# A change to a kernel

A Trainium2 kernel in raw Bass. Each change is traced through the code before it is run; then its result is given, and at the end why.

## The inputs

From the reference program:

~~~python
D_MODEL = 1024
BATCH = 1
SEQ = 512
DEPTH = 2
CHUNK = 64
N_A_LAYERS = DEPTH // 2
N_B_LAYERS = DEPTH - N_A_LAYERS
A_WIDTH = 2 * D_MODEL
A_GROUP_LEN = 128
A_HEAD_CH = 128
A_HEADS = A_WIDTH // A_HEAD_CH
B_HEAD_DIM = 64
B_HEADS = D_MODEL // B_HEAD_DIM
B_WIDTH = B_HEADS * B_HEAD_DIM
B_PREV_CHUNKS = 8
B_BAND = (B_PREV_CHUNKS + 1) * CHUNK
B_LEFT_PAD = B_PREV_CHUNKS * CHUNK
REL_CLIP = 256
N_REL = 2 * REL_CLIP + 1
EPS = 1e-6
NEG_INF = -1e30
DEPTH_2 = 1
HG_HEADS = 8
HG_DIM = 128
HG_WIDTH = HG_HEADS * HG_DIM
HG_CHUNK = 32
MLA_HEADS = 8
QK_NOPE = 128
QK_ROPE = 64
QK_DIM = QK_NOPE + QK_ROPE
V_DIM = 128
Q_LORA = 3 * D_MODEL // 8
KV_LORA = D_MODEL // 4
MLA_WIDTH = MLA_HEADS * V_DIM
Q_BLOCK = 128
ROPE_THETA = 10000.0
N_BRANCH = 2
IN_SPLITS = (HG_WIDTH, HG_WIDTH, HG_WIDTH, HG_WIDTH,
             Q_LORA, KV_LORA, QK_ROPE, MLA_WIDTH,
             N_BRANCH * D_MODEL)
IN_COLS = sum(IN_SPLITS)
_drawn_inputs = setup_inputs
def setup_inputs(seed=0):
    out = dict(first_inputs(seed))
    for name, value in second_inputs(seed + 1).items():
        if name != "x":
            out[name + "_2"] = value
    return out
def setup_inputs(seed=0):
    import zlib
    import numpy as np
    out = dict(_drawn_inputs(seed))
    spreads = {}
    factors = {'a_norm_g': 3.305,
     'a_ln_g': 8.0,
     'a_ln_b': 8.0,
     'kv_norm_g': 8.0,
     'b_norm_g': 8.0,
     'final_norm_g': 2.71,
     'norm_g_2': 5.962,
     'b_gate_2': 8.0,
     'lb_logits_2': 8.0,
     'hg_norm_g_2': 28.646,
     'q_a_g_2': 8.0,
     'kv_a_g_2': 8.0,
     'final_norm_g_2': 7.745}
    for name, (base, spread) in spreads.items():
        noise = np.random.default_rng([zlib.crc32(name.encode()), seed]).standard_normal(out[name].shape)
        drawn = base * np.exp(spread * noise) if base else spread * noise
        out[name] = __import__('jax').numpy.asarray(drawn.astype(out[name].dtype))
    for name, factor in factors.items():
        out[name] = (out[name] * factor).astype(out[name].dtype)
    return out
~~~

## The kernel

This version passes the check below. Parts that the changes do not touch are left out, as marked.

~~~python
from contextlib import ExitStack
import numpy as np
import concourse.bass as bass
from concourse import mybir
F32 = mybir.dt.float32
F32R = mybir.dt.float32r
U32 = mybir.dt.uint32
ALU = mybir.AluOpType
ACT = mybir.ActivationFunctionType
P = 128
S = 512
D = 1024
KT = D // P
TT = S // P
AW = 2048
AH = AW // P
# ... lines 17 to 82 left out
class Steps:
    def __init__(self, sem, names, rounds=1, prime=0):
        self.sem, self.names, self.rounds, self.prime = sem, list(names), rounds, prime
        self.n, self.next = len(self.names), 0
        assert len(set(self.names)) == self.n
    def did(self, name):
        assert self.names[self.next % self.n] == name, (name, self.names[self.next % self.n])
        self.next += 1
        return self.sem
    def at(self, name, r=0):
        return (r + self.prime) * self.n + (self.names.index(name) + 1)
    def all(self):
        return (self.rounds + self.prime) * self.n
def build(nc, xt, w, vecs, ws, bs, relx, fins, consts, masks_hg, masks_ml, xs, rel_tab, tk, out):
    ctx = ExitStack()
    with ctx:
# ... lines 99 to 125 left out
        rt2 = sb("rt2", [P, 8, TT], F32)
# ... lines 127 to 136 left out
        with ExitStack() as scope:
# ... lines 138 to 140 left out
            diag = sb("diag", [P, 2, S], F32, scope)
# ... lines 142 to 169 left out
        with ExitStack() as scope:
# ... lines 171 to 174 left out
            hf = sb("hf", [P, S], F32, scope)
# ... lines 176 to 182 left out
            hq = sb("hq", [P, S], F32, scope)
# ... lines 184 to 201 left out
        def av_at(q, half, t, side):
            return av[q][:, 4 * half:4 * half + 4, t, BD * side:BD * (side + 1)]
        hv = [u[:, 0:KT, :].rearrange("p h (t v) -> p h t v", v=P) for u in (yhi, ylo)]
# ... lines 205 to 233 left out
        banks = ctx.enter_context(nc.psum_tensor("banks", [P, 8 * S], F32))
        bank = [banks[:, i * S:(i + 1) * S] for i in range(8)]
# ... lines 236 to 248 left out
        def steps(name, names, rounds=1, prime=0):
            s = Steps(sem(name), names, rounds, prime)
            all_steps.append(s)
            return s
        def numbered(name, n):
            return [f"{name}{i}" for i in range(n)]
        proP = steps("pro_pe", ["tok", "wide"])
        proA = steps("pro_act", [f"{n}{t}" for j in range(TT) for n in ("hi", "sq") for t in (2 * j, 2 * j + 1)]
                     + ["exp", "tok", "wide"])
        pieces = [f"{n}{t}" for j in range(TT) for n in ("lo", "acc") for t in (2 * j, 2 * j + 1)]
        pieces.remove("acc0")
        proV = steps("pro_dve", pieces + ["max", "sub0", "sub1", "mean", "inv", "sum", "lbinv", "low", "high", "minus",
                                          "diag"])
        n0 = (None, steps("n0_act", numbered("hi", KT)),
              steps("n0_dve", ["full0"]
                    + [name for k in range(1, KT) for name in (f"full{k}", f"lo{k - 1}")] + [f"lo{KT - 1}"]))
        nbP = steps("nb_pe", ["tok", "wide"])
        nbA = steps("nb_act", ["root"] + numbered("hi", 2 * KT))
# ... lines 267 to 275 stand in the diff
        vV = steps("v_dve", numbered("stats", TT), 4)
        vaA = steps("va_act", ["root"])
        vaV = steps("va_dve", ["mask", "ones", "aggr", "eps", "inv", "shift"])
        uzP = steps("uz_pe", ["rows", "mix0", "mix1"], 8, prime=1)
        uzA = steps("uz_act", ["vhi", "whi", "u0", "u1", "mixed0", "mixed1", "z0", "z1"], 8, prime=1)
        uzV = steps("uz_dve", ["norm", "vlo", "wlo", "bb"] + [f"{n}{q}" for q in range(2)
                    for n in ("affine", "shift", "gate", "y", "yhi", "ylo")], 8, prime=1)
        w1A = steps("w1_act", ["sq", "hi"], KT)
        w1V = steps("w1_dve", ["x", "acc", "lo"], KT)
        avP = steps("av_pe", numbered("v", TT - 1), 2)
        avA = steps("av_act", numbered("hi", TT), 2)
        avV = steps("av_dve", numbered("lo", TT), 2)
# ... lines 288 to 298 left out
        hvP = steps("hv_pe", numbered("v", TT - 1), 2)
        hvA = steps("hv_act", numbered("hi", TT), 2)
        hvV = steps("hv_dve", numbered("lo", TT), 2)
# ... lines 302 to 304 left out
        htP = steps("ht_pe", ["kt", "diag", "cross", "u", "o"], HH)
        htA = steps("ht_act", ["z", "kthi", "shi", "sthi"], HH)
        htV = steps("ht_dve", ["ktlo", "diag", "near", "mid", "far", "slo", "st1", "st2", "st3", "stlo"], HH)
        hoP = steps("ho_pe", ["ms"], HH)
        hoA = steps("ho_act", ["sq", "sqhi", "ln", "root"], HH)
# ... lines 310 to 312 left out
        dnP = steps("dn_pe", ["tok", "wide"])
        dnA = steps("dn_act", numbered("sq", QL + KL) + ["kp", "root", "wide0", "wide1"] + numbered("hi", QL + KL))
        dnV = steps("dn_dve", ["q1", "q2", "k1"] + ["turn"] + numbered("cross", 4) + ["sum", "mean", "inv", "kplo", "diag"]
                    + ["full0"] + [name for t in range(1, QL + KL) for name in (f"full{t}", f"lo{t - 1}")]
# ... lines 317 to 322 left out
        mrV = steps("mr_dve", ["turn"] + numbered("cross", 4) + ["sum", "lo0", "lo1"], MH // 2)
# ... lines 324 to 336 left out
        w3P = steps("w3_pe", numbered("g", KT))
        w3A = steps("w3_act", numbered("sq", TT)
                    + [name for t in range(TT) for name in (f"sq{TT + t}", f"root{t}", f"low{t}")])
# ... lines 340 to 351 left out
        def f32(ap):
            return ap.bitcast(F32)
        def parts(slab):
            if slab in RING:
                return whi[:, RING[slab] % 4, :], wlo[:, RING[slab] % 4, :]
            tiles = slice(2 * slab[1], 2 * slab[1] + 2)
            return [u[:, tiles, :].rearrange("p k n -> p (k n)") for u in (yhi, ylo)]
# ... lines 359 to 362 left out
        def _(sp):
# ... lines 364 to 367 left out
            for n in range(NSLAB):
# ... lines 369 to 377 left out
                for q in range(2):
                    if n == AT["av", 2]:
                        sp.wait_ge(st_rel, 16)
                        sp.wait_ge(atM.sem, atM.all())
# ... lines 382 to 405 left out
        def _(pool):
            pool.wait_ge(first_hi, 1)
            nc.gpsimd.tensor_tensor(wlo[:, 0, 0:S], raw[:, 0, 0:S], f32(whi[:, 0, 0:S]), ALU.subtract).then_inc(first_lo, 1)
            for n in range(NSLAB):
# ... lines 410 to 412 left out
                nc.gpsimd.tensor_tensor(lo[:, begin:width], raw[:, n % 2, begin:width], f32(hi[:, begin:width]),
                                        ALU.subtract).then_inc(lo_done, 1)
        @block.tensor
        def _(pe):
# ... lines 417 to 421 left out
            def slab(name, i, dst, rhs, first=True, last=True, between=None, tiles=None, offset=0, heads=None,
                     ks=range(KT)):
                hi, lo = parts((name, i))
                pe.wait_ge(lo_done, LD[name, i] + 1)
                for k in ks:
                    if tiles:
                        pe.wait_ge(tiles.sem, tiles.at(f"lo{offset + k}"))
                    if heads:
                        pe.wait_ge(heads.sem, heads.at("ylo", k))
                    a = [t[:, k * P:(k + 1) * P] for t in (hi, lo)]
                    b = [t[:, k, :] for t in rhs]
                    done = mm3(dst[:, :], a, b, first and k == 0, last and k == KT - 1)
                    if k == KT - 1:
                        done.then_inc(slab_used, 1)
                    if between:
                        between(k)
            h = (hhi, hlo)
            y_lower = (yhi[:, 0:KT, :], ylo[:, 0:KT, :])
            y_upper = (yhi[:, KT:AH, :], ylo[:, KT:AH, :])
# ... lines 441 to 447 left out
            def token_wide():
                pe.wait_ge(proV.sem, proV.at("diag"))
                pe.wait_ge(vA.sem, vA.at(f"gelu{TT - 1}", 0))
                nc.tensor.matmul(bank[3], ones, r0[:, 1, :], start=True, stop=True).then_inc(proP.did("wide"), 1)
# ... lines 452 to 487 left out
                                pe.wait_ge(proA.sem, proA.at("wide"))
# ... lines 489 to 544 left out
            def at_values(half):
                for j in range(4):
                    n = AT["av", 4 * half + j]
                    pe.wait_ge(lo_done, n + 1)
                    for k, t in slab_pairs(j):
                        if t == 0:
                            if half == 0:
                                pe.wait_ge(w1V.sem, w1V.at("lo", k))
# ... lines 553 to 569 left out
                        if half == 0 and k == 1 and t == TT - 1:
                            pe.wait_ge(nbV.sem, nbV.at("diag"))
                            nc.tensor.matmul(bank[3], ones, adiag, start=True, stop=True).then_inc(nbP.did("wide"), 1)
# ... lines 573 to 628 left out
            pe.wait_ge(auV.sem, auV.all())
# ... lines 630 to 635 left out
            def values(half):
                for j in range(4):
                    n = AT["hv", 4 * half + j]
                    pe.wait_ge(lo_done, n + 1)
                    for k, t in slab_pairs(j):
                        if half == 0 and t == 0:
                            pe.wait_ge(w2V.sem, w2V.at(f"lo{k}"))
                        if half == 1 and k == 0:
                            pe.wait_ge(hvV.sem, hvV.at(f"lo{t}", 0))
# ... lines 645 to 649 left out
                        if half == 0 and k == KT - 2 and t == 0:
                            pe.wait_ge(n2V.sem, n2V.at("diag"))
                            nc.tensor.matmul(bank[3], ones, diag[:, 0, :], start=True,
                                             stop=True).then_inc(n2P.did("wide"), 1)
# ... lines 654 to 656 left out
            def token_sums(t):
                if t == 0:
                    pe.wait_ge(w2V.sem, w2V.all())
# ... lines 660 to 662 left out
                if t == TT - 1:
                    tok.then_inc(n2P.did("tok"), 1)
# ... lines 665 to 672 left out
            def hg_diagonal(s, t):
                if t == 0:
                    pe.wait_ge(hpV.sem, hpV.at("qlo", s))
                    if s >= 1:
                        pe.wait_ge(htV.sem, htV.at("diag", s - 1))
                cols = slice(t * P, (t + 1) * P)
                last = mm3(bank[5][:, cols], [u[:, cols] for u in hks], [u[:, t, 0:P] for u in hqxs], True, True)
                if t == TT - 1:
                    last.then_inc(htP.did("diag"), 1)
            def hg_cross(s, t):
# ... lines 683 to 687 left out
                cols = slice(t * P, (t + 1) * P)
# ... lines 689 to 710 left out
            def hg_updates(s, k):
# ... lines 712 to 718 left out
                last = mm3(bank[4][:, t * P:(t + 1) * P], [u[:, t, :] for u in hkts], [u[:, s, t, :] for u in hv], True,
# ... lines 720 to 722 left out
            def hg_outputs(s, k):
# ... lines 724 to 726 left out
                cols = slice(t * P, (t + 1) * P)
# ... lines 728 to 731 left out
                last = mm3(bank[3][:, cols], [u[:, s, t, :] for u in hv], [u[:, cols] for u in hss], True, t == 0)
# ... lines 733 to 738 left out
                if t == TT - 1:
                    last.then_inc(htP.did("o"), 1)
            for r in range(HH):
                s = r - 1
                scores, updates, outputs = (lambda k: hg_scores(r, k), lambda k: hg_updates(s, k),
                                            lambda k: hg_outputs(s, k))
                if s < 0:
                    scores = updates = outputs = None
                if r >= 1:
# ... lines 748 to 757 stand in the diff
                if r == 0:
                    values(1)
                if r == 0:
                    pe.wait_ge(n2V.sem, n2V.all())
                if r >= 1:
                    pe.wait_ge(htA.sem, htA.at("z", s))
                if r >= 2:
                    pe.wait_ge(hoA.sem, hoA.at("ln", r - 2))
                slab("hz", r, bank[2], h, between=outputs)
            s = HH - 1
            pe.wait_ge(hpA.sem, hpA.at("q", s))
            slab("dn", 0, bank[1], h, between=lambda k: hg_scores(HH, k))
            pe.wait_ge(hpA.sem, hpA.at("f", s))
            slab("dn", 1, bank[0], h, between=lambda k: hg_updates(s, k))
# ... lines 772 to 775 left out
            slab("dn", 2, bank[2], h, between=lambda k: hg_outputs(s, k))
# ... lines 777 to 815 left out
            def ml_attended(s):
                pe.wait_ge(mtV.sem, mtV.at("plo", s))
                pe.wait_ge(mvV.sem, mvV.at("lo1", s // 2))
                cols = slice((s % 2) * P, (s % 2 + 1) * P)
# ... lines 820 to 823 left out
            def ml_values(p):
# ... lines 825 to 828 left out
                for t in range(TT):
                    cols = slice(t * P, (t + 1) * P)
# ... lines 831 to 835 left out
            def ml_scores(r):
                pe.wait_ge(mpV.sem, mpV.at("klo", r))
                pe.wait_ge(mrV.sem, mrV.at("lo1", r // 2))
                for t, (b, c) in enumerate([(5, QW[2]), (6, 0), (5, 0), (4, 0)]):
                    cols, keys, to = slice(t * P, (t + 1) * P), slice(0, QW[t]), bank[b][:, c:c + QW[t]]
# ... lines 841 to 851 left out
            pe.wait_ge(mzA.sem, mzA.all())
            slab("g0", 0, bank[7], h)
            pe.wait_ge(dnV.sem, dnV.at("diag"))
            for g, b in enumerate((6, 3)):
                wide = nc.tensor.matmul(bank[b], ones, ddiag[:, g, :], start=True, stop=True)
            wide.then_inc(dnP.did("wide"), 1)
            pe.wait_ge(mcA.sem, mcA.at("gate", 0))
            pe.wait_ge(hoV.sem, hoV.all())
            slab("pa", 0, bank[7], y_lower)
            for r in range(MH):
# ... lines 862 to 864 left out
                if r == 1:
                    pe.wait_ge(dnV.sem, dnV.all())
# ... lines 867 to 890 left out
            def residual_turned(g):
                if g == 0:
                    pe.wait_ge(ld_x3, 16)
                    pe.wait_ge(mtV.sem, mtV.all())
# ... lines 895 to 900 left out
            pe.wait_ge(mvV.sem, mvV.all())
# ... lines 902 to 918 left out
                        pe.wait_ge(mgV.sem, mgV.at("lo", k))
# ... lines 920 to 923 left out
            pe.wait_ge(mgA.sem, mgA.all())
# ... lines 925 to 928 left out
            pe.wait_ge(x3V.sem, x3V.all())
# ... lines 930 to 932 left out
        def _(act):
# ... lines 934 to 951 left out
            def used(name, i):
                act.wait_ge(slab_used, AT[name, i] + 1)
            act.wait_ge(ld_vec, 16)
            for j in range(TT):
                if j:
                    cut()
                for t in (2 * j, 2 * j + 1):
# ... lines 959 to 963 left out
                    if t == 0:
                        act.wait_ge(ld_first, 16)
                        nc.scalar.activation(whi[:, 0, 0:S], raw[:, 0, 0:S], ACT.Copy).then_inc(first_hi, 1)
# ... lines 967 to 972 left out
            for r in range(4):
                for j in range(4):
                    if r or j:
                        cut()
                    if r == 1 and j == 1:
                        act.wait_ge(proP.sem, proP.at("wide"))
                        nc.scalar.activation(r0[:, 0, :], bank[3], ACT.Copy).then_inc(proA.did("wide"), 1)
                    k = 4 * r + j - 6
                    if 0 <= k < KT:
                        act.wait_ge(n0[2].sem, n0[2].at(f"full{k}"))
                        nc.scalar.activation(hhi[:, k, :], full0[:, k % 3, :], ACT.Copy).then_inc(n0[1].did(f"hi{k}"), 1)
# ... lines 984 to 1000 left out
            nc.scalar.activation(rstd[:, 2, :], rstd[:, 1, :], ACT.Sqrt).then_inc(vaA.did("root"), 1)
            for i in range(0, 8):
# ... lines 1003 to 1005 left out
                nc.scalar.activation(vhi[:, :, :], vraw[:, :, bass.ds(i * 2 * P, 2 * P)],
                                     ACT.Copy).then_inc(uzA.did("vhi"), 1)
                act.wait_ge(ld_wt, 32 * i + 32)
                nc.scalar.activation(wts[:, :, 0, :], wt[:, :, :], ACT.Copy).then_inc(uzA.did("whi"), 1)
# ... lines 1010 to 1027 left out
            act.wait_ge(uzV.sem, uzV.all())
            act.dma_start(x[:, :, :], xt).then_inc(ld_x1, 16)
            for m in range(KT):
# ... lines 1031 to 1036 left out
                nc.scalar.activation(hhi[:, m, :], x[:, m, :], ACT.Copy, scale=col("kv_g", m)).then_inc(w1A.did("hi"), 1)
            def at_values(half):
                for t in range(TT):
                    if t < TT - 1:
                        act.wait_ge(avP.sem, avP.at(f"v{t}", half))
# ... lines 1042 to 1048 left out
            def keys(i):
# ... lines 1050 to 1052 left out
                nc.scalar.activation(khi[:, :], bank[0], ACT.Copy).then_inc(akA.did("khi"), 1)
            def queries(i):
                used("aq", i)
                nc.scalar.activation(qhi[:, :], bank[1], ACT.Copy, scale=BD ** -0.5).then_inc(akA.did("qhi"), 1)
            def turned(i):
                for q in range(2):
                    act.wait_ge(auP.sem, auP.at(f"t{q}", i))
                    nc.scalar.activation(phi[:, q, :], banks[:, AB[q]:AB[q] + SW], ACT.Copy).then_inc(auA.did(f"phi{q}"), 1)
            def lower_terms(i):
                for q in (1, 0):
                    to, of = slice(BD * q, BD * (q + 1)), slice(BD * (1 - q), BD * (2 - q))
# ... lines 1064 to 1066 left out
                    nc.scalar.activation(ao[to, :], bank[AO[i][q]][of, :], ACT.Copy).then_inc(auA.did(f"low{q}"), 1)
            def weights_of(i):
# ... lines 1069 to 1076 left out
                used("az", i)
# ... lines 1078 to 1082 left out
            nc.scalar.activation(rt1[:, 2, :], rt1[:, 1, :], ACT.Sqrt).then_inc(nbA.did("root"), 1)
            cut()
            for k in range(2 * KT):
# ... lines 1086 to 1089 left out
                act.wait_ge(nbV.sem, nbV.at(f"full{k}"))
                to = yhi[:, k, :]
                nc.scalar.activation(to, nfull[:, k % 3, :], ACT.Copy).then_inc(nbA.did(f"hi{k}"), 1)
# ... lines 1093 to 1111 left out
            for m in range(KT):
                cut()
                act.wait_ge(w2V.sem, w2V.at(f"x{m}"))
                nc.scalar.activation(yhi[:, KT + m, :], x[:, m, :], ACT.Copy,
# ... lines 1116 to 1123 left out
            def hg_values(half):
                for t in range(TT):
                    if t < TT - 1:
                        act.wait_ge(hvP.sem, hvP.at(f"v{t}", half))
                    else:
                        used("hv", 4 * half + 3)
                    nc.scalar.activation(hv[0][:, 4 * half:4 * half + 4, t, :],
                                         bank[4 + t].rearrange("p (h v) -> p h v", v=P), ACT.Copy,
                                         scale=rt2[:, 6, t:t + 1]).then_inc(hvA.did(f"hi{t}"), 1)
            cut()
            act.wait_ge(w2V.sem, w2V.at(f"x{KT - 1}"))
            act.dma_start(xs, x[:, :, :]).then_inc(st_x, 16)
# ... lines 1136 to 1148 stand in the diff
                act.wait_ge(htP.sem, htP.at("o", u))
                nc.scalar.activation(ho[:, 0, :], bank[3], ACT.Square).then_inc(hoA.did("sq"), 1)
                act.wait_ge(hoA.sem, hoA.at("sq", u))
                act.wait_ge(hpV.sem, hpV.at("k", min(u + 1, HH - 1)))
                nc.scalar.activation(hsqhi[:, :], ho[:, 0, :], ACT.Copy).then_inc(hoA.did("sqhi"), 1)
            def hg_root(u):
                act.wait_ge(hoP.sem, hoP.at("ms", u))
                nc.scalar.activation(ho[:, 1, :], sum_bank(u), ACT.Ln, bias=eps, scale=1.0 / P).then_inc(hoA.did("ln"), 1)
                act.wait_ge(hoA.sem, hoA.at("ln", u))
                nc.scalar.activation(ho[:, 1, :], ho[:, 1, :], ACT.Exp, scale=-0.5).then_inc(hoA.did("root"), 1)
            def hg_silu_z(s):
                used("hz", s)
# ... lines 1161 to 1163 left out
            def ml_silu_z(u):
                used("mz", u)
                nc.scalar.activation(mzg[:, u, :], bank[7], ACT.Silu).then_inc(mzA.did("z"), 1)
            def hg_keys(s):
                act.wait_ge(htP.sem, htP.at("kt", s))
                if s >= 1:
                    act.wait_ge(htP.sem, htP.at("u", s - 1))
                nc.scalar.activation(hkts[0][:, :, :], bank[4][:, 0:3 * P].rearrange("p (t d) -> p t d", d=P),
                                     ACT.Copy).then_inc(htA.did("kthi"), 1)
            def hg_scores(s):
                act.wait_ge(htV.sem, htV.at("far", s))
                if s >= 1:
                    act.wait_ge(htP.sem, htP.at("o", s - 1))
                nc.scalar.activation(hss[0][:, :], hs[:, :], ACT.Copy).then_inc(htA.did("shi"), 1)
            def hg_states(s):
# ... lines 1179 to 1191 stand in the diff
                act.wait_ge(hpA.sem, hpA.at("f", r))
                nc.scalar.activation(hf[:, :], he[:, :], ACT.Ln, bias=lb[:, 2, r:r + 1],
                                     scale=lb[:, 3, r:r + 1]).then_inc(hpA.did("log"), 1)
            def hg_decays(r):
                act.wait_ge(hpV.sem, hpV.at("b", r))
                nc.scalar.activation(heb[:, :], hb[:, :], ACT.Exp).then_inc(hpA.did("eb"), 1)
                nc.scalar.activation(hen[:, :], hb[:, :], ACT.Exp, scale=-1.0).then_inc(hpA.did("en"), 1)
                act.wait_ge(hpV.sem, hpV.at("rest", r))
                nc.scalar.activation(hd[:, :], hd[:, :], ACT.Exp).then_inc(hpA.did("ed"), 1)
                act.wait_ge(hpV.sem, hpV.at("four", r))
                nc.scalar.activation(hfac[:, :, 1:11], hx[:, :, 1:11], ACT.Exp).then_inc(hpA.did("fac"), 1)
            def hg_halves(r):
# ... lines 1204 to 1206 left out
                nc.scalar.activation(hks[0][:, :], hen[:, :], ACT.Copy).then_inc(hpA.did("khi"), 1)
                act.wait_ge(hpV.sem, hpV.at("kout", r))
                nc.scalar.activation(hkos[0][:, :], hd[:, :], ACT.Copy).then_inc(hpA.did("kohi"), 1)
                act.wait_ge(hpV.sem, hpV.at("three", r))
                nc.scalar.activation(hqxs[0][:, :, :], hqx[:, :, :], ACT.Copy).then_inc(hpA.did("qhi"), 1)
                act.wait_ge(hpV.sem, hpV.at("qb", r))
                nc.scalar.activation(hqbs[0][:, r % 2, :, :], hqb[:, :, :], ACT.Copy).then_inc(hpA.did("qbhi"), 1)
            act.dma_start(hm[:, :], masks_hg).then_inc(ld_hm, 16)
            for r in range(HH + 1):
# ... lines 1216 to 1227 left out
                if r == 0:
# ... lines 1229 to 1237 left out
                    hg_values(1)
# ... lines 1239 to 1262 left out
            for t, b in enumerate(DN_BANK):
                used("dn", t)
# ... lines 1265 to 1268 left out
            nc.scalar.activation(mkp[:, 0, :], mt1[:, 0, :], ACT.Copy).then_inc(dnA.did("kp"), 1)
            act.wait_ge(dnV.sem, dnV.at("inv"))
            nc.scalar.activation(rt3[:, 2, :, :], rt3[:, 1, :, :], ACT.Sqrt).then_inc(dnA.did("root"), 1)
# ... lines 1272 to 1281 left out
                    act.wait_ge(mgV.sem, mgV.at("lo", m - 2))
# ... lines 1283 to 1292 left out
            act.wait_ge(dnP.sem, dnP.at("wide"))
            for g, b in enumerate((6, 3)):
                nc.scalar.activation(wides[:, g, :], bank[b], ACT.Copy).then_inc(dnA.did(f"wide{g}"), 1)
            for t in range(QL + KL):
                act.wait_ge(dnV.sem, dnV.at(f"full{t}"))
                nc.scalar.activation(lhi[:, t, :], dsq[:, t, :], ACT.Copy).then_inc(dnA.did(f"hi{t}"), 1)
            cut()
            act.wait_ge(dnV.sem, dnV.all())
            for r in range(MH):
# ... lines 1302 to 1305 left out
                nc.scalar.activation(mq[:, 0, :], bank[0], ACT.Copy).then_inc(mpA.did("qhi"), 1)
                cut()
                used("qk", r)
                nc.scalar.activation(mk[:, 0, :], bank[2], ACT.Copy).then_inc(mpA.did("khi"), 1)
                if r >= 1:
                    ml_probabilities(r - 1)
                if even:
                    act.wait_ge(mrV.sem, mrV.at("sum", p))
                    for q in range(2):
                        rows = slice(ROPE * q, ROPE * (q + 1))
                        nc.scalar.activation(mqp[rows, q, :], mt1[rows, 0, :], ACT.Copy).then_inc(mrA.did(f"hi{q}"), 1)
# ... lines 1317 to 1322 left out
                if even:
# ... lines 1324 to 1326 left out
                    for b in range(2):
                        nc.scalar.activation(mv2[:, 0, 2 * b:2 * b + 2, :], bank[b].rearrange("p (t v) -> p t v", t=2),
                                             ACT.Copy).then_inc(mvA.did(f"hi{b}"), 1)
# ... lines 1330 to 1339 left out
            act.wait_ge(mtP.sem, mtP.all())
# ... lines 1341 to 1343 left out
            for m in range(KT):
                act.wait_ge(mgV.sem, mgV.at("sum", m))
                nc.scalar.activation(mgh[:, m, :], mcg[:, m % 2, :], ACT.Copy).then_inc(mhA.did("hi"), 1)
# ... lines 1347 to 1352 left out
            for at, (g, t) in enumerate(GROUPS):
# ... lines 1354 to 1359 left out
                if g == 1:
                    act.wait_ge(w3V.sem, w3V.at(f"inv{t}"))
                    nc.scalar.activation(rt1[:, 2, t:t + 1], rt1[:, 1, t:t + 1], ACT.Sqrt).then_inc(w3A.did(f"root{t}"), 1)
                    act.wait_ge(w3A.sem, w3A.at(f"root{t}"))
# ... lines 1364 to 1368 left out
        def _(dve):
# ... lines 1370 to 1373 left out
            def used(name, i):
                dve.wait_ge(slab_used, AT[name, i] + 1)
# ... lines 1376 to 1423 left out
            dve.wait_ge(proA.sem, proA.at("wide"))
# ... lines 1425 to 1446 left out
            dve.wait_ge(vaA.sem, vaA.at("root"))
# ... lines 1448 to 1450 left out
            for i in range(0, 8):
# ... lines 1452 to 1458 left out
                V.tensor_tensor(vlo[:, :, :], vraw[:, :, bass.ds(i * 2 * P, 2 * P)], f32(vhi[:, :, :]),
                                ALU.subtract).then_inc(uzV.did("vlo"), 1)
                dve.wait_ge(uzA.sem, uzA.at("whi", i))
                V.tensor_tensor(wts[:, :, 1, :], wt[:, :, :], f32(wts[:, :, 0, :]), ALU.subtract).then_inc(uzV.did("wlo"), 1)
# ... lines 1463 to 1470 left out
                for q in range(2):
# ... lines 1472 to 1488 left out
                    V.tensor_tensor(ylo[:, bass.ds(2 * i + q, 1), :], mt[:, q:q + 1, :], f32(yh),
                                    ALU.subtract).then_inc(uzV.did(f"ylo{q}"), 1)
            dve.wait_ge(uzV.sem, uzV.all())
# ... lines 1492 to 1495 left out
            for m in range(KT):
# ... lines 1497 to 1504 left out
                dve.wait_ge(w1A.sem, w1A.at("hi", m))
                V.scalar_tensor_tensor(hlo[:, m, :], x[:, m, :], cols("kv_g", KT)[m], f32(hhi[:, m, :]), ALU.mult,
                                       ALU.subtract).then_inc(w1V.did("lo"), 1)
# ... lines 1508 to 1511 left out
            dve.wait_ge(nbA.sem, nbA.at("root"))
            V.tensor_tensor(adiag.rearrange("p (t n) -> p t n", n=P), ident.unsqueeze(1).to_broadcast([P, TT, P]),
                            rt1[:, 2, :].unsqueeze(2).to_broadcast([P, TT, P]), ALU.mult).then_inc(nbV.did("diag"), 1)
            dve.wait_ge(nbP.sem, nbP.at("wide"))
            gains = cols("kv_g", KT) + cols("b_g", KT)
            for k in range(2 * KT + 1):
                if k < 2 * KT:
                    if k >= 3:
                        dve.wait_ge(nbV.sem, nbV.at(f"lo{k - 3}"))
                    V.scalar_tensor_tensor(nfull[:, k % 3, :], x[:, k % KT, :], gains[k], bank[3], ALU.mult,
                                           ALU.mult).then_inc(nbV.did(f"full{k}"), 1)
                if k >= 1:
                    dve.wait_ge(nbA.sem, nbA.at(f"hi{k - 1}"))
                    V.tensor_tensor(ylo[:, k - 1, :], nfull[:, (k - 1) % 3, :], f32(yhi[:, k - 1, :]),
                                    ALU.subtract).then_inc(nbV.did(f"lo{k - 1}"), 1)
            def at_values(half):
                for t in range(TT):
                    dve.wait_ge(avA.sem, avA.at(f"hi{t}", half))
                    for q in range(2):
                        got = bank[4 + t].rearrange("p (h v) -> p h v", v=P)[:, :, BD * q:BD * (q + 1)]
                        hi, to = f32(av_at(q, half, t, q)), av_at(q, half, t, 1 - q)
                        if half == 0:
                            lo = V.scalar_tensor_tensor(to, got, rt1[:, 2, t:t + 1], hi, ALU.mult, ALU.subtract)
                        else:
                            lo = V.tensor_tensor(to, got, hi, ALU.subtract)
                    lo.then_inc(avV.did(f"lo{t}"), 1)
            def queries(i):
                dve.wait_ge(akA.sem, akA.at("qhi", i))
                V.scalar_tensor_tensor(qlo[:, :], bank[1], BD ** -0.5, f32(qhi[:, :]), ALU.mult,
                                       ALU.subtract).then_inc(akV.did("qlo"), 1)
            def keys(i):
                dve.wait_ge(akA.sem, akA.at("khi", i))
                V.tensor_tensor(klo[:, :], bank[0], f32(khi[:, :]), ALU.subtract).then_inc(akV.did("klo"), 1)
            def turned(i):
                for q in range(2):
                    dve.wait_ge(auA.sem, auA.at(f"phi{q}", i))
                    V.tensor_tensor(plo[:, q, :], banks[:, AB[q]:AB[q] + SW], f32(phi[:, q, :]),
                                    ALU.subtract).then_inc(auV.did(f"plo{q}"), 1)
            def outputs(i):
                for q in (1, 0):
                    rows = slice(BD * q, BD * (q + 1))
                    dve.wait_ge(auA.sem, auA.at(f"low{q}", i))
                    V.tensor_tensor(ay[rows, :], bank[AO[i][q]][rows, :], ao[rows, :], ALU.add).then_inc(auV.did(f"sum{q}"), 1)
            def gated(i):
# ... lines 1556 to 1561 left out
                V.tensor_tensor(hlo[:, i, :], ay[:, :], f32(hhi[:, i, :]), ALU.subtract).then_inc(auV.did("ylo"), 1)
# ... lines 1563 to 1603 left out
            for m in range(KT):
                used("w2", m)
                V.tensor_tensor(x[:, m, :], x[:, m, :], bank[W2B[m % 4]], ALU.add).then_inc(w2V.did(f"x{m}"), 1)
                dve.wait_ge(w2A.sem, w2A.at(f"hi{m}"))
                V.scalar_tensor_tensor(ylo[:, KT + m, :], x[:, m, :], g12[:, m:m + 1], f32(yhi[:, KT + m, :]), ALU.mult,
                                       ALU.subtract).then_inc(w2V.did(f"lo{m}"), 1)
# ... lines 1610 to 1616 left out
            dve.wait_ge(n2P.sem, n2P.at("tok"))
            V.tensor_scalar(rt2[:, 0, :], bank[0][:, 0:TT], 1.0 / D, EPS, ALU.mult, ALU.add).then_inc(n2V.did("mean"), 1)
            dve.wait_ge(n2V.sem, n2V.at("mean"))
            V.reciprocal(rt2[:, 5, :], rt2[:, 0, :]).then_inc(n2V.did("inv"), 1)
            dve.wait_ge(n2V.sem, n2V.at("inv"))
            V.scalar_tensor_tensor(rt2[:, 1, :], bank[0][:, TT:2 * TT], 1.0 / D, rt2[:, 5, :], ALU.mult,
                                   ALU.mult).then_inc(n2V.did("part"), 1)
            dve.wait_ge(n2V.sem, n2V.at("part"))
            V.tensor_scalar(rt2[:, 2, :], rt2[:, 1, :], 1.0, EPS, ALU.mult, ALU.add).then_inc(n2V.did("eps"), 1)
            dve.wait_ge(n2V.sem, n2V.at("eps"))
            V.reciprocal(rt2[:, 3, :], rt2[:, 2, :]).then_inc(n2V.did("inv2"), 1)
            dve.wait_ge(n2V.sem, n2V.at("inv2"))
            V.tensor_tensor(rt2[:, 4, :], rt2[:, 3, :], rt2[:, 5, :], ALU.mult).then_inc(n2V.did("both"), 1)
# ... lines 1630 to 1636 stand in the diff
                        dve.wait_ge(n2V.sem, n2V.at(f"lo{k - 3}"))
                    V.scalar_tensor_tensor(nfull[:, k % 3, :], x[:, k, :], g12[:, k:k + 1], bank[3], ALU.mult,
                                           ALU.mult).then_inc(n2V.did(f"full{k}"), 1)
                if k >= 1:
# ... lines 1641 to 1654 stand in the diff
                return ap.rearrange("p (b c i) -> p b c i", c=HB, i=HC)
            def spread(ap, shape):
                return ap.to_broadcast([P, *shape])
            def hg_square(u):
                dve.wait_ge(hoA.sem, hoA.at("sqhi", u))
                V.tensor_tensor(hsqlo[:, :], ho[:, 0, :], f32(hsqhi[:, :]), ALU.subtract).then_inc(hoV.did("sqlo"), 1)
            def hg_norm(u):
                dve.wait_ge(hoA.sem, hoA.at("root", u))
                V.scalar_tensor_tensor(ho[:, 0, :], bank[3], cols("hg_g", 1)[0], ho[:, 1, :], ALU.mult,
                                       ALU.mult).then_inc(hoV.did("norm"), 1)
            def hg_finish(u):
# ... lines 1666 to 1670 left out
                V.tensor_tensor(ylo[:, u, :], ho[:, 0, :], f32(yhi[:, u, :]), ALU.subtract).then_inc(hoV.did("ylo"), 1)
            def hg_stage(s):
                dve.wait_ge(htA.sem, htA.at("kthi", s))
                V.tensor_tensor(hkts[1][:, :, :], bank[4][:, 0:3 * P].rearrange("p (t d) -> p t d", d=P),
                                f32(hkts[0][:, :, :]), ALU.subtract).then_inc(htV.did("ktlo"), 1)
                dve.wait_ge(htP.sem, htP.at("diag", s))
                hs3, mask = blocks(hs[:, :]), hm[:, S:S + P + CROSS].bitcast(U32).unsqueeze(1)
                V.copy_predicated(hs3, spread(mask[:, :, 0:P], (TT, P)), blocks(bank[5])).then_inc(htV.did("diag"), 1)
                dve.wait_ge(htP.sem, htP.at("cross", s))
                cross = banks[:, 6 * S:8 * S].rearrange("p (b t) -> p b t", t=2 * P)
                for before, name, c, at in (("diag", "near", 1, 0), ("near", "mid", 2, 3 * HC), ("mid", "far", 3, 5 * HC)):
# ... lines 1682 to 1686 left out
                V.tensor_tensor(hss[1][:, :], hs[:, :], f32(hss[0][:, :]), ALU.subtract).then_inc(htV.did("slo"), 1)
# ... lines 1688 to 1696 left out
                V.tensor_tensor(hsts[1][:, :, :], hst[:, :, :], f32(hsts[0][:, :, :]),
                                ALU.subtract).then_inc(htV.did("stlo"), 1)
                if s >= 1:
                    hg_finish(s - 1)
            def hg_project(r):
# ... lines 1702 to 1705 left out
                V.tensor_tensor_scan(hb[:, :], hm[:, 0:S], hf[:, :], 0.0, ALU.mult, ALU.add).then_inc(hpV.did("b"), 1)
                dve.wait_ge(hpV.sem, hpV.at("b", r))
                b3 = hb[:, :].rearrange("p (n c) -> p n c", c=HC)
                V.tensor_tensor(hd[:, :].rearrange("p (n c) -> p n c", c=HC),
                                b3[:, :, HC - 1:HC].to_broadcast([P, NCH, HC]), b3,
                                ALU.subtract).then_inc(hpV.did("rest"), 1)
# ... lines 1712 to 1722 left out
                V.tensor_tensor(hqx[:, :, 0:P], blocks(hq[:, :]), blocks(heb[:, :]), ALU.mult).then_inc(hpV.did("qin"), 1)
# ... lines 1724 to 1742 left out
                V.tensor_tensor(hks[1][:, :], hen[:, :], f32(hks[0][:, :]), ALU.subtract).then_inc(hpV.did("klo"), 1)
                dve.wait_ge(hpA.sem, hpA.at("kohi", r))
                V.tensor_tensor(hkos[1][:, :], hd[:, :], f32(hkos[0][:, :]), ALU.subtract).then_inc(hpV.did("kolo"), 1)
                dve.wait_ge(hpA.sem, hpA.at("qhi", r))
                V.tensor_tensor(hqxs[1][:, :, :], hqx[:, :, :], f32(hqxs[0][:, :, :]),
                                ALU.subtract).then_inc(hpV.did("qlo"), 1)
                dve.wait_ge(hpA.sem, hpA.at("qbhi", r))
                V.tensor_tensor(hqbs[1][:, r % 2, :, :], hqb[:, :, :], f32(hqbs[0][:, r % 2, :, :]),
                                ALU.subtract).then_inc(hpV.did("qblo"), 1)
# ... lines 1752 to 1757 left out
            dve.wait_ge(hzV.sem, hzV.all())
# ... lines 1759 to 1790 left out
            def ml_output(s):
# ... lines 1792 to 1797 left out
                V.tensor_tensor(ylo[:, KT + s, :], mt1[:, 1, :], f32(yhi[:, KT + s, :]),
                                ALU.subtract).then_inc(mtV.did("ylo"), 1)
# ... lines 1800 to 1814 left out
            V.tensor_tensor(mkp[:, 1, :], mt1[:, 0, :], f32(mkp[:, 0, :]), ALU.subtract).then_inc(dnV.did("kplo"), 1)
            dve.wait_ge(dnA.sem, dnA.at("root"))
            V.tensor_tensor(ddiag[:, :, :].rearrange("p g (t n) -> p (g t) n", n=P),
                            ident.unsqueeze(1).to_broadcast([P, 2 * TT, P]),
                            rt3[:, 2, :, :].rearrange("p g t -> p (g t)").unsqueeze(2).to_broadcast([P, 2 * TT, P]),
                            ALU.mult).then_inc(dnV.did("diag"), 1)
            gains = cols("qa_g", QL) + cols("kva_g", KL)
            for t in range(QL + KL + 1):
                if t < QL + KL:
                    dve.wait_ge(dnA.sem, dnA.at(f"wide{t // QL}"))
                    V.scalar_tensor_tensor(dsq[:, t, :], bank[DN_BANK[t]], gains[t], wides[:, t // QL, :], ALU.mult,
                                           ALU.mult).then_inc(dnV.did(f"full{t}"), 1)
                if t >= 1:
                    dve.wait_ge(dnA.sem, dnA.at(f"hi{t - 1}"))
                    V.tensor_tensor(llo[:, t - 1, :], dsq[:, t - 1, :], f32(lhi[:, t - 1, :]),
                                    ALU.subtract).then_inc(dnV.did(f"lo{t - 1}"), 1)
# ... lines 1831 to 1898 left out
                dve.wait_ge(mhA.sem, mhA.at("hi", m))
                V.tensor_tensor(mgl[:, m, :], mcg[:, m % 2, :], f32(mgh[:, m, :]), ALU.subtract).then_inc(mgV.did("lo"), 1)
# ... lines 1901 to 1934 left out
def _weights(i):
# ... lines 1936 to 1942 left out
    hq, hf, hi, hz, cq, ckv, kr, mz, gl = np.split(wi, cuts, axis=1)
# ... lines 1944 to 2006 left out
~~~

## The check

Each version is built for the chip and then run in the instruction-level simulator with its race detector on. The run must end, and the outputs must be finite and agree with the reference within bounds. A version can fail by a data race, a semaphore race, a deadlock, NaN or inf, wrong values, a read of memory that it has not written, or a refusal by the build. The simulator fills memory that was never written with NaN and refuses most reads of bytes that still belong to an earlier tile. The race detector takes semaphore waits and drains, with what follows from them, as order. Queue order serves between TensorE's matmuls and transposes, except in the row-tile case below; on another engine it does not order a compute instruction's write after an earlier compute instruction's read, whatever the distance. It also counts as data races, when nothing orders them, two engines on one PSUM bank and 32-partition quadrant, reads included; two matmuls from different row tiles of one tiling mode into one bank and quadrant; and two Pool instructions in which different Q7 cores both read or both write the same 16 partitions, the cores being counted from each operand's start partition. A wait on an engine's compute instruction covers its earlier compute instructions. Most reads of SBUF or PSUM bytes last written under another tensor's name are refused, padding included.

## Change 1, to the kernel above

~~~diff
--- before.py
+++ after.py
@@ -267,9 +267,10 @@
         nbV = steps("nb_dve", ["mean", "inv", "diag", "full0"]
                     + [name for k in range(1, 2 * KT) for name in (f"full{k}", f"lo{k - 1}")] + [f"lo{2 * KT - 1}"])
         n2P = steps("n2_pe", ["tok", "wide"])
-        n2A = steps("n2_act", ["root"] + numbered("hi", KT))
+        n2A = steps("n2_act", ["root", "wide"] + numbered("hi", KT))
         n2V = steps("n2_dve", ["mean", "inv", "part", "eps", "inv2", "both", "diag", "full0"]
-                    + [name for k in range(1, KT) for name in (f"full{k}", f"lo{k - 1}")] + [f"lo{KT - 1}"])
+                    + [name for k in range(1, KT)
+                       for name in ((f"full{k}", f"lo{k - 1}") if k != 6 else (f"full{k}", f"lo{k - 1}", "q0"))] + [f"lo{KT - 1}", "f0"])
         x3P = steps("x3_pe", ["turn0", "turn1"])
         x3V = steps("x3_dve", numbered("x", KT))
         vA = steps("v_act", numbered("gelu", TT), 4)
@@ -748,10 +749,10 @@
                     pe.wait_ge(hpA.sem, hpA.at("q", r - 1))
                 if r == 1:
                     pe.wait_ge(hvV.sem, hvV.all())
-                slab("hq", r, bank[1], h, between=scores, tiles=n2V if r == 0 else None)
+                slab("hq", r, bank[1], h if r else y_upper, between=scores)
                 if r >= 1:
                     pe.wait_ge(hpA.sem, hpA.at("f", r - 1))
-                slab("hf", r, bank[0], h, between=updates)
+                slab("hf", r, bank[0], h if r else y_upper, between=updates)
                 if s >= 0:
                     pe.wait_ge(htV.sem, htV.at("far", s))
                     slab("mz", s, bank[7], h)
@@ -1136,13 +1137,15 @@
             act.wait_ge(n2V.sem, n2V.at("both"))
             nc.scalar.activation(rt2[:, 6:8, :], rt2[:, 4:6, :], ACT.Sqrt).then_inc(n2A.did("root"), 1)
             cut()
+            act.wait_ge(n2P.sem, n2P.at("wide"))
+            nc.scalar.activation(diag[:, 1, :], bank[3], ACT.Copy).then_inc(n2A.did("wide"), 1)
             for k in range(KT):
                 act.wait_ge(n2V.sem, n2V.at(f"full{k}"))
                 nc.scalar.activation(hhi[:, k, :], nfull[:, k % 3, :], ACT.Copy).then_inc(n2A.did(f"hi{k}"), 1)
-                if k in (3, 7):
+                if k in (3, 5):
                     cut()
-            hg_values(0)
-            act.wait_ge(n2V.sem, n2V.all())
+                if k == 3:
+                    hg_values(0)
             def hg_square(u):
                 if u >= 1:
                     act.wait_ge(hoV.sem, hoV.at("ylo", u - 1))
@@ -1179,13 +1182,17 @@
                 act.wait_ge(htV.sem, htV.at("st3", s))
                 nc.scalar.activation(hsts[0][:, :, :], hst[:, :, :], ACT.Copy).then_inc(htA.did("sthi"), 1)
             def hg_query(r):
-                used("hq", r)
-                if r >= 1:
+                if r == 0:
+                    act.wait_ge(n2V.sem, n2V.at("q0"))
+                else:
+                    used("hq", r)
                     act.wait_ge(hpV.sem, hpV.at("qin", r - 1))
                 nc.scalar.activation(hq[:, :], bank[1], ACT.Silu).then_inc(hpA.did("q"), 1)
             def hg_forget(r):
-                used("hf", r)
-                if r >= 1:
+                if r == 0:
+                    act.wait_ge(n2V.sem, n2V.at("f0"))
+                else:
+                    used("hf", r)
                     act.wait_ge(hpV.sem, hpV.at("k", r - 1))
                 nc.scalar.activation(he[:, :], bank[0], ACT.Sigmoid).then_inc(hpA.did("f"), 1)
                 act.preload_act_table_set("natural_log_exp_and_others")
@@ -1630,7 +1637,14 @@
             dve.wait_ge(n2A.sem, n2A.at("root"))
             V.tensor_tensor(diag[:, 0, :].rearrange("p (t n) -> p t n", n=P), ident.unsqueeze(1).to_broadcast([P, TT, P]),
                             rt2[:, 6, :].unsqueeze(2).to_broadcast([P, TT, P]), ALU.mult).then_inc(n2V.did("diag"), 1)
-            dve.wait_ge(n2P.sem, n2P.at("wide"))
+            def hg_values(half):
+                for t in range(TT):
+                    dve.wait_ge(hvA.sem, hvA.at(f"hi{t}", half))
+                    heads = slice(4 * half, 4 * half + 4)
+                    V.scalar_tensor_tensor(hv[1][:, heads, t, :], bank[4 + t].rearrange("p (h v) -> p h v", v=P),
+                                           rt2[:, 6, t:t + 1], f32(hv[0][:, heads, t, :]), ALU.mult,
+                                           ALU.subtract).then_inc(hvV.did(f"lo{t}"), 1)
+            dve.wait_ge(n2A.sem, n2A.at("wide"))
             for k in range(KT + 1):
                 if k < KT:
                     if k >= 3:
@@ -1641,14 +1655,13 @@
                     dve.wait_ge(n2A.sem, n2A.at(f"hi{k - 1}"))
                     V.tensor_tensor(hlo[:, k - 1, :], nfull[:, (k - 1) % 3, :], f32(hhi[:, k - 1, :]),
                                     ALU.subtract).then_inc(n2V.did(f"lo{k - 1}"), 1)
-            def hg_values(half):
-                for t in range(TT):
-                    dve.wait_ge(hvA.sem, hvA.at(f"hi{t}", half))
-                    heads = slice(4 * half, 4 * half + 4)
-                    V.scalar_tensor_tensor(hv[1][:, heads, t, :], bank[4 + t].rearrange("p (h v) -> p h v", v=P),
-                                           rt2[:, 6, t:t + 1], f32(hv[0][:, heads, t, :]), ALU.mult,
-                                           ALU.subtract).then_inc(hvV.did(f"lo{t}"), 1)
-            hg_values(0)
+                if k == 4:
+                    hg_values(0)
+                if k == 6:
+                    used("hq", 0)
+                    V.tensor_tensor(bank[1], bank[1], diag[:, 1, :], ALU.mult).then_inc(n2V.did("q0"), 1)
+            used("hf", 0)
+            V.tensor_tensor(bank[0], bank[0], diag[:, 1, :], ALU.mult).then_inc(n2V.did("f0"), 1)
             def blocks(ap):
                 return ap.rearrange("p (b t) -> p b t", t=P)
             def chunks(ap):
~~~

### Trace

1. Hunks in order:
 - Step lists: `n2A` gains `wide`; `n2V` gains `q0` after `lo5` and `f0` at the end.
 - TensorE: slabs `hq` 0 and `hf` 0 read `y_upper` instead of `h`, and the `tiles=n2V` waits go. Banks 1 and 0.
 - ScalarE: a copy of bank 3 into `diag[:, 1, :]`; the second `cut()` moves from k=7 to k=5; `hg_values(0)` moves behind k=3; the `n2V.all()` wait goes.
 - ScalarE: `hg_query(0)` waits `q0` and `hg_forget(0)` waits `f0`.
 - VectorE: the definition of `hg_values` moves up, and the first wait becomes `n2A` `wide`.
 - VectorE: `hg_values(0)` runs at k=4, `q0` scales bank 1 at k=6, `f0` scales bank 0 after the loop.

2. Do the lists match the calls? `n2V` holds mean, inv, part, eps, inv2, both, diag, full0; then full1, lo0, up to full6, lo5, q0; then full7, lo6, lo7, f0. The loop gives full0 at k=0, full1 and lo0 at k=1, full6 and lo5 then `q0` at k=6, full7 and lo6 at k=7, lo7 at k=8, then `f0`. They match. That is 8+14+1+1+1 = 25 increments. `n2A` is root, wide, hi0 to hi7, as issued. All other waits go through `at(name)` or `all()`, so they shift with the lists.

3. Is the arithmetic the same? `full{k}` is `x[:, k] * g12[:, k] * bank[3]`. `y_upper` holds `yhi[:, KT + m]`, with `ylo[:, KT + m]` as `x * g12 - yhi`. Bank 3 is `ones` times the diagonal of `rt2[:, 6]`, one root per token along the free axis, equal on all partitions. The projection contracts channels, so multiplying its [P, 512] output by that row equals projecting the normalised input. `diag[:, 1, :]` is the fp32 copy of that row. Only rounding changes. `hz` 0 still uses `h`.

4. Are the operands of slab `hq` 0 ready without `tiles`? `values(0)` waits `w2V.at(f"lo{k}")` for every k, and `token_sums(0)` waits `w2V.all()`. Each lo follows its ScalarE hi through `w2A`. `y_upper` is therefore complete. `hv` lies in tiles 0 to KT-1 and does not meet tiles KT and up.

5. Can `hf` 0 overwrite the token sums? VectorE reads `bank[0][:, 0:TT]` in mean and `[:, TT:2*TT]` in part. TensorE has waited `n2V.at("diag")` before the wide matmul, and diag follows part. That wait stands in `values(0)`, ahead of both slabs. Bank 1's possible earlier reader, the w2 sums through `W2B`, is covered by `w2V.all()`.

6. PSUM overlap. ScalarE copies bank 3 after `n2P` wide; VectorE's full0 waits `n2A` wide, so the two reads of bank 3 are ordered. VectorE's `q0` touches bank 1 after `used("hq", 0)`, while TensorE is at bank 0 or banks 4 to 7. `f0` touches bank 0 after `used("hf", 0)`, while TensorE runs `values(1)` on banks 4 to 7 or waits for `n2V.all()`. ScalarE reads bank 1 after `q0` and bank 0 after `f0`. For `hq` 1, TensorE waits `hpA` q 0; for `hf` 1, `hpA` f 0.

7. Moved `hg_values(0)`: ScalarE reads bank 4+t after its v step (t=3 after `used("hv", 3)`); VectorE reads the bank after that `hi{t}`. ScalarE is then on another bank. The later full and hi instructions read bank 3 or SBUF. `values(1)` waits `hvV` lo{t} before overwriting. ScalarE's scale `rt2[:, 6, t:t+1]` is its own earlier write, so queue order is not enough: full3, already waited for by hi3, follows VectorE's wait on `n2A` root.

8. Legality of `q0` and `f0`: one PSUM input, one SBUF input, fp32 output in PSUM with the same pattern as the input. The Trainium skill's PSUM page allows a VectorE instruction one PSUM tensor input and requires 4-byte writes. Both conditions hold.

9. Can the interleave deadlock? ScalarE's hi7 needs full7, behind `q0`, which needs slab `hq` 0 cast. `slab_pairs(3)` holds k=6 and 7, and TensorE waits for slab `hv` 3 before issuing the `n2P` wide matmul. In the old code full0 needed that matmul, and hi0 came before the k=3 cut, so `hv` 3 was cast earlier. `hq` 0 is then cast by the k=3 cut at the latest, and `hf` 0 by the k=5 cut at the latest. A cut needing an older ring slot meets `hv` slabs that TensorE finishes without any n2V step beyond diag.

10. The other half of the cycle: hi3 needs full3. VectorE at k=4 issues full4, lo3, then waits for ScalarE's values, which come right after hi3 and the cut. hi4 finds full4 issued. hi5 needs full5, issued after VectorE's values. hi6 needs full6, issued before the `used("hq", 0)` wait. hi7 follows `q0`. At the end `f0` needs only `hf` 0, which precedes `values(1)` on TensorE. No cycle is seen. The cut count remains two.

11. What did the removed ScalarE `n2V.all()` guard? After it come `act.dma_start(hm[:, :], masks_hg)` and the write of `hq`. `diag` is allocated in one `ExitStack` scope, `hf` and `hq` in a later one, so the later scope may reuse bytes of the earlier. At the `hm` DMA, ScalarE has waited for full7, while lo6, lo7 and `f0` may still be pending; `f0` reads `diag[:, 1, :]`. The `hq` write follows `q0` and need not follow `f0`. Is there byte overlap? The allocation lines around `diag`, the line of `hm` and those before `hq` are left out, so no offset can be formed. No printed line orders these accesses if they do overlap. `he` is written after `f0`, and VectorE's own later scratch writes in `hg_project` come after its loop with a `hpA` chain behind `f0`. This place stays open.

12. Is `diag[:, 1, :]` free when ScalarE writes it? `diag` is [P, 2, S], the prologue's work precedes the vector phases, and the n2 code already writes half 0 under the same name. Its reads in `q0` and `f0` follow `n2A` wide, so written bytes and name agree. `nfull` slots keep their wait for `lo{k - 3}`.

13. Weighing: counts, arithmetic, bank order and the slab chain close on printed lines. The riskiest new access is `f0`'s late read of `diag[:, 1, :]` beside the `hm` load and the `hq` write, where only unseen placement decides; the bank accesses themselves close by `used("hf", 0)` and `n2V.at("f0")`. The forecast is a pass, with a data race as the main alternative.

Verdict before the run: it passes the check (chance of passing: 62 in 100).

### Result

The version passed the check. It also gave the right result on a Trainium2 chip.

## Why change 1 passed

A near version failed with a data race:

~~~text
PsumBankConflict: PSUM bank conflict (core 0): Activation READ(banks) and the earlier DVE READ(banks) both use PSUM bank 3, partitions 0-31, and nothing orders them: the earlier instruction is DVE instruction #659 and engine Activation is only synchronized with DVE instructions through #657.
[cut]
~~~

From that version to this one:

~~~diff
--- before.py
+++ after.py
@@ -1645,5 +1645,5 @@
                                            rt2[:, 6, t:t + 1], f32(hv[0][:, heads, t, :]), ALU.mult,
                                            ALU.subtract).then_inc(hvV.did(f"lo{t}"), 1)
-            dve.wait_ge(n2P.sem, n2P.at("wide"))
+            dve.wait_ge(n2A.sem, n2A.at("wide"))
             for k in range(KT + 1):
                 if k < KT:
@@ -1659,5 +1659,4 @@
                     hg_values(0)
                 if k == 6:
-                    dve.wait_ge(n2A.sem, n2A.at("wide"))
                     used("hq", 0)
                     V.tensor_tensor(bank[1], bank[1], diag[:, 1, :], ALU.mult).then_inc(n2V.did("q0"), 1)
~~~

The change could most easily have broken at bank 3. ScalarE now reads it with `nc.scalar.activation(diag[:, 1, :], bank[3], ACT.Copy)`, and VectorE reads the same bank in every `full{k}`, starting with `full0`. Both depend on the `n2P` `wide` matmul.

The line that separates them is `dve.wait_ge(n2A.sem, n2A.at("wide"))` ahead of the loop: `full0` starts only after the copy has completed.

The near version waited there only for `n2P` `wide`, which ScalarE also waits for, and took the `n2A` wait at k=6, after `full0` to `full6` had been issued. The message reports an Activation read and an earlier DVE read of bank 3, with DVE #659 unordered and ordering only through #657. It does not name the statements; #659 is likely `full1`, and #657 likely `diag`, the step TensorE awaited before the wide matmul.

The deciding rule is in the check: two engines on one bank and quadrant need an order, reads included. The Trainium skill's PSUM page says the same of the chip, counting ScalarE read against VectorE read as a collision with mostly wrong data. The near version on a chip is not run.

With `n2A` `wide` awaited first, the same wait also covers the later reads of `diag[:, 1, :]` by `q0` and `f0`, so dropping it at k=6 loses nothing.

The trace in hindsight. The forecast was right. Step 6 decided it: it pairs the ScalarE copy with `full0` and closes the pair by the `n2A` `wide` wait, which the near version lacked ahead of the loop and took only at k=6. Step 13 ranked `f0`'s read of `diag[:, 1, :]` as riskier, yet the near fault lay at bank 3. 

The recount of `n2V`, 8+14+1+1+1 = 25, holds. Step 9 rested on left-out lines: the bodies of `cut` and `slab_pairs`. Step 11 left open whether `diag` shares bytes with `hm` or `hq` once ScalarE's `n2V.all()` wait was gone. The pass shows no race there in the simulator, without telling whether placement or order protects it; the right result on the chip agrees but proves no order.

To carry over. When a new ScalarE read of a PSUM bank is added beside VectorE reads of that bank, check that one engine waits for the other's completed step, since a shared wait on the matmul that filled the bank orders neither read against the other.
